# A change to a kernel

A Trainium2 kernel in Tile. Each change is traced through the code before it is run; then its result is given, and at the end why.

## The inputs

From the reference program:

~~~python
D_MODEL = 2048
BATCH = 1
SEQ = 256
DEPTH = 2
N_A_LAYERS = DEPTH // 2
N_B_LAYERS = DEPTH - N_A_LAYERS
CHUNK = 128
A_WIDTH = D_MODEL
A_GROUPS = 8
A_GROUP_DIM = A_WIDTH // A_GROUPS
HEAD_DIM = 64
N_Q_HEADS = D_MODEL // HEAD_DIM
N_KV_HEADS = 4
Q_PER_KV = N_Q_HEADS // N_KV_HEADS
WINDOW = 128
ROPE_THETA = 10000.0
D_FF = 4 * D_MODEL
LN_EPS = 1e-5
DEEPNORM_ALPHA = (2.0 * DEPTH) ** 0.25
DEEPNORM_BETA = (8.0 * DEPTH) ** -0.25
kernel_name = "yoco_sgu_swa_sink_deepnorm_trunk"
_drawn_inputs = setup_inputs
def setup_inputs(seed: int = 0) -> dict:
    key = jax.random.key(seed)
    ks = jax.random.split(key, 20)
    f32 = jnp.float32
    def nrm(k, shape, scale):
        return jax.random.normal(k, shape, f32) * scale
    x = jax.random.normal(ks[0], (BATCH, SEQ, D_MODEL), f32)
    a_w_in = nrm(ks[1], (N_A_LAYERS, D_MODEL, 2 * A_WIDTH), D_MODEL ** -0.5)
    a_b_in = nrm(ks[2], (N_A_LAYERS, 2 * A_WIDTH), 0.02)
    a_ln_v_g = 1.0 + nrm(ks[3], (N_A_LAYERS, A_WIDTH), 0.02)
    a_ln_v_b = nrm(ks[4], (N_A_LAYERS, A_WIDTH), 0.02)
    a_w_s = nrm(ks[5], (N_A_LAYERS, A_GROUPS, CHUNK, CHUNK), CHUNK ** -0.5)
    a_b_s = 1.0 + nrm(ks[6], (N_A_LAYERS, A_GROUPS, CHUNK), 0.1)
    a_w_out = nrm(ks[7], (N_A_LAYERS, A_WIDTH, D_MODEL), DEEPNORM_BETA * A_WIDTH ** -0.5)
    w_k = nrm(ks[8], (D_MODEL, N_KV_HEADS * HEAD_DIM), D_MODEL ** -0.5)
    w_v = nrm(ks[9], (D_MODEL, N_KV_HEADS * HEAD_DIM), DEEPNORM_BETA * D_MODEL ** -0.5)
    kv_w = jnp.concatenate([w_k, w_v], axis=-1)
    kv_b = nrm(ks[10], (2 * N_KV_HEADS * HEAD_DIM,), 0.02)
    b_w_q = nrm(ks[11], (N_B_LAYERS, D_MODEL, N_Q_HEADS * HEAD_DIM), D_MODEL ** -0.5)
    b_b_q = nrm(ks[12], (N_B_LAYERS, N_Q_HEADS * HEAD_DIM), 0.02)
    b_sinks = nrm(ks[13], (N_B_LAYERS, N_Q_HEADS), 1.0)
    b_w_o = nrm(ks[14], (N_B_LAYERS, N_Q_HEADS * HEAD_DIM, D_MODEL),
                DEEPNORM_BETA * (N_Q_HEADS * HEAD_DIM) ** -0.5)
    mlp_w_up = nrm(ks[15], (DEPTH, D_MODEL, D_FF), DEEPNORM_BETA * D_MODEL ** -0.5)
    mlp_w_down = nrm(ks[16], (DEPTH, D_FF, D_MODEL), DEEPNORM_BETA * D_FF ** -0.5)
    ln_g = 1.0 + nrm(ks[17], (DEPTH, 2, D_MODEL), 0.02)
    ln_b = nrm(ks[18], (DEPTH, 2, D_MODEL), 0.02)
    return {"x": x, "a_w_in": a_w_in, "a_b_in": a_b_in, "a_ln_v_g": a_ln_v_g,
            "a_ln_v_b": a_ln_v_b, "a_w_s": a_w_s, "a_b_s": a_b_s, "a_w_out": a_w_out,
            "kv_w": kv_w, "kv_b": kv_b, "b_w_q": b_w_q, "b_b_q": b_b_q,
            "b_sinks": b_sinks, "b_w_o": b_w_o, "mlp_w_up": mlp_w_up,
            "mlp_w_down": mlp_w_down, "ln_g": ln_g, "ln_b": ln_b}
def setup_inputs(seed=0):
    import zlib
    import numpy as np
    out = dict(_drawn_inputs(seed))
    spreads = {}
    factors = {'a_b_in': 8.0,
     'a_ln_v_g': 31.234,
     'a_ln_v_b': 31.882,
     'kv_b': 7.821,
     'b_b_q': 64.0,
     'b_sinks': 8.0,
     'a_b_s': 3.63,
     'b_w_q': 2.919}
    for name, (base, spread) in spreads.items():
        noise = np.random.default_rng([zlib.crc32(name.encode()), seed]).standard_normal(out[name].shape)
        drawn = base * np.exp(spread * noise) if base else spread * noise
        out[name] = __import__('jax').numpy.asarray(drawn.astype(out[name].dtype))
    for name, factor in factors.items():
        out[name] = (out[name] * factor).astype(out[name].dtype)
    return out
~~~

## The kernel

This version passes the check below. Parts that the changes do not touch are left out, as marked.

~~~python
from contextlib import ExitStack
from functools import partial
import numpy as np
import concourse.bass as bass
import concourse.tile as tile
from concourse import mybir
from concourse._compat import with_exitstack
from concourse.masks import make_identity
F32 = mybir.dt.float32
F32R = mybir.dt.float32r
AF = mybir.ActivationFunctionType
ALU = mybir.AluOpType
AX = mybir.AxisListType
P = 128
S = 256
NT = S // P
D = 2048
NK = D // P
DFF = 4 * D
CHUNKS = ((1024, 1),) * 7 + ((1024, 0),)
HD = 64
NQH = D // HD
NKV = 4
QPK = NQH // NKV
NG = 8
ALPHA = 4.0 ** 0.25
EPS = 1e-5
NEG = -3.0e38
TILE = 1024
RAW = 4
SLOTS = 5
EXTRA_SLOTS = 4
STATIONARY = (0, 7, 5, 4, 6, 2, 3)
HELD = (0, 2, 3, 4)
SCORES = (3, 5, 7)
FLIPS = (7, 9, 11)
VALUES = (9, 11, 13)
TAIL_LEAD = 6
TAIL_TURNS = (11, 12, 13, 13)
HEAD_LEAD = 8
HEAD_TURNS = (5, 7, 7, 8)
KV_TURNS = (4, 5, 6, 7)
def down_steps(groups, rounds):
    plain = [("plain", (n, i)) for n in range(2 * rounds, 4) for i in range(2 * groups)]
    if not rounds:
        return plain
    steps = []
    for part in (range(4), range(4, 7)):
        steps += [("strassen", (g, o)) for g in range(groups) for o in part]
    every = -(-len(steps) // len(plain))
    out = []
    for i, step in enumerate(steps):
        out.append(step)
        if (i + 1) % every == 0 and plain:
            out.append(plain.pop(0))
    return out + plain
class Weights:
    def __init__(self, tc, pool, wide, tiles, homes, operands):
        self.tc, self.nc, self.pool, self.wide = tc, tc.nc, pool, wide
        self.tiles, self.homes, self.operands = tiles, homes, operands
        self.others = []
        self.later = []
        self.borrowed, self.borrowed_from = [], 0
        self.raw, self.parts, self.held = {}, {}, []
        self.n_raw = self.n_split = self.n_used = 0
        self.free = {"w": SLOTS, "extra": 0}
        self.free_raw = RAW
        self.pairs = []
        self.extra, self.extra_end = None, 0
        self.in_order = False
    def lend(self, pool, end):
        self.extra, self.extra_end = pool, end
        self.free["extra"] = EXTRA_SLOTS
    def borrow(self, tile, first):
        self.borrowed, self.borrowed_from = [(tile[:, i, 0], tile[:, i, 1]) for i in range(4)], first
    def _place(self, n):
        if n >= self.borrowed_from and self.borrowed:
            return "borrowed", *self.borrowed.pop(0)
        for kind, pool, bufs in (("extra", self.extra, EXTRA_SLOTS), ("w", self.pool, SLOTS)):
            left = self.extra_end - n
            if self.free[kind] and (0 < left <= EXTRA_SLOTS or left > 2 * EXTRA_SLOTS
                                    if kind == "extra" else not 0 < left <= EXTRA_SLOTS):
                self.free[kind] -= 1
                return kind, *(pool.tile([P, TILE], F32R, tag=f"w_{part}", bufs=bufs, name=f"w_{part}")
                               for part in ("hi", "lo"))
        return None
    def ahead(self, n_split=None):
        nc = self.nc
        n_split = len(self.operands) if n_split is None else n_split
        while self.n_split < min(n_split, len(self.operands)):
            place = self._place(self.n_split)
            if place is None:
                break
            kind, hi, lo = place
# ... lines 95 to 109 left out
            self.n_split += 1
    def end(self, n):
        self.raw.pop(n)
        if self.homes[n] == "w":
            self.free_raw += 1
            return
        for pair in self.pairs:
            if n in pair[1]:
                pair[2].append(n)
        self.pairs = [pair for pair in self.pairs if len(pair[2]) < 2]
    def pieces(self, n):
        return [slice(0, TILE // 2), slice(TILE // 2, TILE)] if n == 0 else [slice(0, TILE)]
    def load(self, n):
        while self.n_raw < min(n, len(self.tiles)):
            if self.homes[self.n_raw] == "w":
# ... lines 125 to 127 left out
                raw = self.pool.tile([P, TILE], F32, tag="w_raw", bufs=RAW, name="w_raw")
            else:
                if not self.pairs or len(self.pairs[-1][1]) == 2:
                    if len(self.pairs) == 2:
                        break
                    self.pairs.append((self.wide.tile([P, 2, TILE], F32, tag="wide", name="w_wide"),
                                       [], []))
                pair, began, _ = self.pairs[-1]
                raw = pair[:, len(began)]
                began.append(self.n_raw)
            for s in self.pieces(self.n_raw):
                self.dma(raw[:, s], self.tiles[self.n_raw][:, s])
            self.raw[self.n_raw] = raw
            self.n_raw += 1
            if self.others:
                self.dma(*self.others.pop(0))
    def dma(self, out, in_):
        self.tc.keep_in_program_order(self.nc.sync.dma_start(out=out, in_=in_))
    def get(self, ahead=None):
        n = self.n_used
        self.n_used += 1
        self.ahead(None if ahead is None else n + 1 + ahead)
        self.load(len(self.tiles))
        for stages in self.later:
            stages.pop(0)()
        self.later[:] = [stages for stages in self.later if stages]
        hi, lo, kind = self.parts.pop(n)
        self.held.append(kind)
        return hi, lo
    def release(self):
        kind = self.held.pop(0)
        if kind != "borrowed":
            self.free[kind] += 1
@with_exitstack
def trunk(ctx: ExitStack, tc: tile.TileContext, t, out):
    nc = tc.nc
    const = ctx.enter_context(tc.tile_pool(name="const", bufs=1))
    wpool = ctx.enter_context(tc.tile_pool(name="wpool", bufs=1))
    big = ctx.enter_context(tc.tile_pool(name="big", bufs=1))
    bc = ctx.enter_context(tc.tile_pool(name="bc", bufs=2))
    work = ctx.enter_context(tc.tile_pool(name="work", bufs=2))
    small = ctx.enter_context(tc.tile_pool(name="small", bufs=2))
    psum = ctx.enter_context(tc.tile_pool(name="psum", bufs=2, space=bass.MemoryType.PSUM))
    tiles, homes, operands = [], [], []
    ends = {}
    def add_tiles(new):
        for w in new:
            tiles.append(w)
            homes.append("w")
            operands.append((len(tiles) - 1, None, (len(tiles) - 1,)))
    def add_down(width, rounds, down):
        groups = width // 512
        at = {}
        for kind, i in down_steps(groups, rounds):
            if kind == "plain":
                add_tiles([down.pop(0)])
                continue
            g, o = i
            for name in {0: ("B11",), 1: ("B22", "B12"), 5: ("B21",)}.get(o, ()):
                at[g, name] = len(tiles)
                tiles.append(down.pop(0))
                homes.append("wide" if name in ("B11", "B12") else "w")
            b11, b12, b22, b21 = (at.get((g, name)) for name in ("B11", "B12", "B22", "B21"))
            operands.append([(b11, None, ()),
                             (b22, (b11, b12), ()),
                             (b11, (b12, b22), ()),
                             (b12, (b11, b22), (b12, b22)),
                             (b11, None, ()),
                             (b21, (b11, b21), (b21,)),
                             (b11, None, (b11,))][o])
    def tiles_of(name):
        w = t[name]
        return [w[i] for i in range(w.shape[0])]
    for name in ("win_v", "win_u", "wout", "mlp0", "kv", "wq", "wo", "mlp1"):
        if name.startswith("mlp"):
            up, down = tiles_of("up" + name[3:]), tiles_of("down" + name[3:])
            for width, rounds in CHUNKS:
                n_up = width * D // (P * TILE)
                add_tiles(up[:n_up])
                del up[:n_up]
                add_down(width, rounds, down)
        else:
            some = tiles_of(name)
            if name == "wo":
                some = some[0:6] + some[8:14] + some[6:8] + some[14:]
            add_tiles(some)
        ends[name] = len(operands)
    weights = Weights(tc, wpool, bc, tiles, homes, operands)
    ident = const.tile([P, P], F32, name="ident")
    make_identity(nc, ident)
    half = const.tile([P, 1], F32, name="half")
    nc.gpsimd.memset(half, -0.5)
    warm = const.tile([P, 1], F32, name="warm")
    nc.scalar.activation(out=warm, in_=half, func=AF.Gelu)
    zeros = work.tile([P, 512], F32, tag="part", name="zeros")
    nc.vector.memset(zeros, 0.0)
    for n in range(2):
        ps = psum.tile([P, 512], F32, tag="aux", name="ps_w")
        nc.tensor.matmul(out=ps, lhsT=zeros[:, 0:P], rhs=zeros, start=True, stop=True)
    def load_wide(name):
        c = bc.tile([P, D], F32, tag="wide", name=f"b_{name}")
        for s in (slice(0, D // 2), slice(D // 2, D)):
            weights.others.append((c[:, s], t[name][:, s].partition_broadcast(P)))
        return c
    def high(dst_hi, src):
        nc.scalar.copy(out=dst_hi, in_=src)
    def low(dst_lo, src, dst_hi):
        nc.vector.tensor_tensor(out=dst_lo, in0=src, in1=dst_hi.bitcast(F32), op=ALU.subtract)
    def split(dst_hi, dst_lo, src):
        high(dst_hi, src)
        low(dst_lo, src, dst_hi)
    def by_halves(x):
        return lambda k, part, tok: x[:, k, part * S + tok * P:part * S + (tok + 1) * P]
    def by_pairs(x):
        return lambda k, part, tok: x[:, k // 2, part, k % 2 * NT + tok, :]
    def row_steps(stat, apart=None, nk=NK):
        if apart:
            ps = [psum.tile([P, 512], F32, tag=apart, name="ps_r") for tok in range(NT)]
        else:
            both = psum.tile([P, NT, 512], F32, tag="mm", name="ps_r")
            ps = [both[:, tok, :] for tok in range(NT)]
        def step(i, tok, hi, lo):
            for j in range(2):
                k = 2 * i + j
                wh, wl = hi[:, j * 512:(j + 1) * 512], lo[:, j * 512:(j + 1) * 512]
                xh, xl = (stat(k, part, tok) for part in range(2))
                first, last = k == 0, k == nk - 1
                nc.tensor.matmul(out=ps[tok], lhsT=xh, rhs=wh, start=first, stop=False)
                nc.tensor.matmul(out=ps[tok], lhsT=xh, rhs=wl, start=False, stop=False)
                nc.tensor.matmul(out=ps[tok], lhsT=xl, rhs=wh, start=False, stop=last)
        return ps, [partial(step, i) for i in range(nk // 2)]
    def rows_product(stat, nk=NK):
        ps, steps = row_steps(stat, nk=nk)
        for i, step in enumerate(steps):
            hi, lo = weights.get()
            for tok in range(NT):
                step(tok, hi, lo)
            weights.release()
        return ps
    def col_steps(stat, merged=None):
        if merged is None:
            ps = psum.tile([P, 2, 2 * S], F32, tag="mm", name="ps_c")
# ... lines 270 to 291 left out
                    def low():
                        if tok != 0:
                            nc.tensor.matmul(out=ps[:, b, 0:S], lhsT=lo[:, w], rhs=stat[:, k, 0:S],
                                             start=False, stop=False)
                    for half in ((low, high) if last else (high, low)):
                        half()
        return ps, [partial(step, i) for i in range(NK // 4)]
    def cols_product(stat, fillers=None, merged=None):
        ps, steps = col_steps(stat, merged)
        for i, step in enumerate(steps):
            hi, lo = weights.get()
            step(None, hi, lo)
            weights.release()
            if fillers is not None:
                fillers()
        return ps
    turns = []
    def skewed(steps, lead, done=None, turn_at=()):
        held = []
        for i in range(len(steps) + lead):
# ... lines 312 to 325 left out
    def gather_halves(ps, bias=None):
        part = work.tile([P, 2, S], F32, tag="part", name="part")
        if bias is None:
            nc.scalar.copy(out=part, in_=ps[:, :, S:])
        else:
            for b in range(2):
                nc.scalar.activation(out=part[:, b, :], in_=ps[:, b, S:], func=AF.Identity,
                                     bias=bias[:, b:b + 1])
        full = work.tile([P, 2, S], F32, tag="full", name="full")
        nc.vector.tensor_tensor(out=full, in0=ps[:, :, 0:S], in1=part, op=ALU.add)
        return full
    def stats_tile():
        return small.tile([P, NT, 4, 6], F32, tag="stats", name="stats")
    def moments(stats, tok):
        mv = small.tile([P, 2], F32, tag="mv", bufs=4, name="mv")
        nc.vector.bn_aggr(out=mv, in_=stats[:, tok])
        ve = small.tile([P, 1], F32, tag="ve", bufs=4, name="ve")
        nc.vector.tensor_scalar(out=ve, in0=mv[:, 1:2], scalar1=EPS, scalar2=None, op0=ALU.add)
        rstd = small.tile([P, 1], F32, tag="rstd", bufs=4, name="rstd")
        nc.gpsimd.tensor_tensor(out=rstd, in0=ve, in1=half, op=ALU.pow)
        return mv[:, 0:1], rstd
    def norm_rows(acc, stats, g, b, tok, done):
        mu, rstd = moments(stats, tok)
        for q in range(4):
            s = slice(q * 512, (q + 1) * 512)
            a = acc[:, tok, s]
            nc.vector.scalar_tensor_tensor(out=a, in0=a, scalar=mu, in1=g[:, s],
                                           op0=ALU.subtract, op1=ALU.mult)
            nc.vector.scalar_tensor_tensor(out=a, in0=a, scalar=rstd, in1=b[:, s],
                                           op0=ALU.mult, op1=ALU.add)
            done(q)
    def norm_transposed(acc, stats, g, b, xT, tok):
        def turn(q):
            pt = psum.tile([P, 4, P], F32, tag="aux", name="pt")
            for k in range(4):
                kk = slice((4 * q + k) * P, (4 * q + k + 1) * P)
                nc.tensor.transpose(out=pt[:, k, :], in_=acc[:, tok, kk], identity=ident)
            kk = slice(4 * q, 4 * q + 4)
            split(xT[:, kk, tok * P:(tok + 1) * P], xT[:, kk, S + tok * P:S + (tok + 1) * P], pt)
        norm_rows(acc, stats, g, b, tok, lambda q: turns.append(partial(turn, q)))
    def residual(acc, ps, n, stats, scale, toks=range(NT)):
        s = slice(n * 512, (n + 1) * 512)
        for tok in toks:
            nc.vector.scalar_tensor_tensor(out=acc[:, tok, s], in0=acc[:, tok, s], scalar=scale,
                                           in1=ps[tok], op0=ALU.mult, op1=ALU.add)
            if stats is not None:
                nc.vector.bn_stats(out=stats[:, tok, n, :], in_=acc[:, tok, s])
    def last_rows(x, stat, stats, scale, norm, norm_turns=True, ns=(3,), nk=NK):
        ps, steps = {}, []
        for n in ns:
            ps[n], some = row_steps(by_halves(stat), "mm" if n == 3 else "aux", nk)
            steps += some
        def done(i, tok):
            n = ns[i // (nk // 2)]
            if (i + 1) % (nk // 2):
                return
            weights.in_order = weights.in_order or n == ns[-1]
            residual(x, ps[n], n, stats, scale, [tok])
            if n == ns[-1]:
                norm(tok)
        skewed(steps, TAIL_LEAD, done, TAIL_TURNS if norm_turns else ())
    def borrow(tag, first):
        if first < len(operands):
            weights.borrow(big.tile([P, 4, 2, TILE], F32R, tag=tag, name="lent"), first)
    def strassen_steps(hT, groups, n, held, first, scale):
        own = {1: (0, 1, ALU.subtract), 5: (0, 0, ALU.add), 6: (1, 0, ALU.add)}
        banks = {}
        def evict(o, bank):
            if o in own:
                tok, c, op = own[o]
                a = x[:, tok, (n + c) * 512:(n + c + 1) * 512]
                nc.vector.scalar_tensor_tensor(out=a, in0=a, scalar=scale, in1=bank,
                                               op0=ALU.mult, op1=op)
            elif first:
                nc.scalar.copy(out=held[:, HELD.index(o), :], in_=bank)
            else:
                a = held[:, HELD.index(o), :]
                nc.vector.tensor_tensor(out=a, in0=bank, in1=a, op=ALU.add)
            if o == 6 and scale != 1.0:
                a = x[:, 1, (n + 1) * 512:(n + 2) * 512]
                nc.scalar.mul(out=a, in_=a, mul=scale)
        def step(g, o):
            if o not in banks:
                two = psum.tile([P, 2, 512], F32, tag="aux", name="ps_s")
                banks[o], banks[o + 1] = two[:, 0, :], two[:, 1, :]
            hi, lo = weights.get()
            for j in range(2):
                k = 2 * g + j
                wh, wl = hi[:, j * 512:(j + 1) * 512], lo[:, j * 512:(j + 1) * 512]
                xh, xl = (hT[:, k, part, STATIONARY[o], :] for part in range(2))
                start, stop = k == 0, k == 2 * groups - 1
                nc.tensor.matmul(out=banks[o], lhsT=xh, rhs=wh, start=start, stop=False)
                nc.tensor.matmul(out=banks[o], lhsT=xh, rhs=wl, start=False, stop=False)
                nc.tensor.matmul(out=banks[o], lhsT=xl, rhs=wh, start=False, stop=stop)
            weights.release()
            if g == groups - 1:
                evict(o, banks[o])
        return step
    def strassen_end(n, held):
        m1, m5, m7, m6 = (held[:, i, :] for i in range(4))
        (x11, x12), (x21, x22) = ([x[:, tok, (n + c) * 512:(n + c + 1) * 512] for c in range(2)]
                                  for tok in range(NT))
        for out, a, b, op in ((m6, m6, m1, ALU.subtract), (x11, x11, m1, ALU.add),
                              (x21, x21, m6, ALU.subtract), (x21, x21, m7, ALU.add),
                              (m5, m6, m5, ALU.subtract), (x12, x12, m5, ALU.add),
                              (x22, x22, m5, ALU.add), (x22, x22, m7, ALU.subtract)):
            yield partial(nc.vector.tensor_tensor, out=out, in0=a, in1=b, op=op)
    def mlp(x, xT, extra, norm, loads, tags, end):
        stats = stats_tile()
        x_tag, h_tag = tags
        held, ends = None, []
        for fc, (width, rounds) in enumerate(CHUNKS):
            last = fc == len(CHUNKS) - 1
            def act(c, ps):
                part = work.tile([P, 2, S], F32, tag="part", name="part")
                nc.scalar.copy(out=part, in_=ps[:, :, S:])
                full = work.tile([P, 2, S], F32, tag="full", name="full")
                def gather():
                    nc.vector.tensor_tensor(out=full, in0=ps[:, :, 0:S], in1=part, op=ALU.add)
                    if not rounds:
                        nc.vector.scalar_tensor_tensor(out=full, in0=full, scalar=0.0, in1=full,
                                                       op0=ALU.max, op1=ALU.mult)
                if not rounds:
                    hi, lo = (hT[:, 2 * c:2 * c + 2, i * S:(i + 1) * S] for i in range(2))
                    weights.later.append([gather, partial(high, hi, full), partial(low, lo, full, hi)])
                    return
                a = full.rearrange("p b (t q) -> p (b t) q", t=NT)
                his, los = ([hT[:, c, i, h:h + 4] for h in (0, 4)] for i in range(2))
                sums = []
                def square():
                    nc.scalar.activation(out=full, in_=full, func=AF.Relu)
                    nc.scalar.activation(out=full, in_=full, func=AF.Square)
                def add():
                    b = work.tile([P, 4, P], F32, tag="part", name="sums")
                    nc.vector.tensor_tensor(out=b[:, 0:2], in0=a[:, 0:4:3],
                                            in1=a[:, 1:2].to_broadcast([P, 2, P]), op=ALU.subtract)
                    nc.vector.tensor_tensor(out=b[:, 2], in0=a[:, 0], in1=b[:, 1], op=ALU.add)
                    nc.vector.tensor_tensor(out=b[:, 3], in0=b[:, 2], in1=a[:, 2], op=ALU.subtract)
                    high(his[0], a)
                    sums.append(b)
                def both():
                    high(his[1], sums[0])
                    low(los[0], a, his[0])
                    low(los[1], sums[0], his[1])
                weights.later.append([gather, square, add, both])
            c0 = 0
            if last:
                loads()
            if fc == 0:
                c0 = HEAD_LEAD // 4
                heads = [col_steps(xT) for _ in range(c0)]
                skewed([f for _, steps in heads for f in steps], HEAD_LEAD, turn_at=HEAD_TURNS)
            shape = [P, width // 256, 2, 8, P] if rounds else [P, NK, 2 * S]
            hT = big.tile(shape, F32R, tag=h_tag, name="hT")
            stat = by_pairs(hT) if rounds else by_halves(hT)
            scale = ALPHA if fc == 0 else 1.0
            with tc.manual_schedule(engines={mybir.EngineType.DVE, mybir.EngineType.Activation}):
                if fc == 0:
                    for c in range(c0):
                        act(c, heads[c][0])
                for c in range(c0, width // 256):
                    act(c, cols_product(xT))
                    for _ in range(-(-len(ends) // (width // 256 - c))):
                        ends.pop(0)()
                    if c == 2:
                        weights.in_order = False
                if last:
                    borrow(x_tag, end)
                strassen, rows = None, {}
                if rounds:
                    first = held is None
                    if first:
                        held = extra.tile([P, 4, 512], F32, name="held")
                    strassen = strassen_steps(hT, width // 512, 0, held, first, scale)
                for kind, i in down_steps(width // 512, rounds):
                    if kind == "strassen":
                        strassen(*i)
                        continue
                    n, i = i
                    if n >= 2 and last:
                        break
                    if n not in rows:
                        rows[n] = row_steps(stat, nk=width // P)
                    hi, lo = weights.get()
                    for tok in range(NT):
                        rows[n][1][i](tok, hi, lo)
                    weights.release()
                    if i == width // 256 - 1:
                        residual(x, rows[n][0], n, stats if last else None, scale)
                if rounds and not any(r for _, r in CHUNKS[fc + 1:]):
                    ends += strassen_end(0, held)
            if last:
                last_rows(x, hT, stats, scale, partial(norm, stats, hT), end < len(operands), (2, 3),
                          width // P)
    cos = const.tile([P, S], F32, name="cos")
    sin = const.tile([P, S], F32, name="sin")
    bk = const.tile([P, 2], F32, name="bk")
    bq = const.tile([P, NK], F32, name="bq")
    sink = const.tile([P, NQH], F32, name="sink")
    mask = const.tile([P, 2 * P], F32, name="mask")
# ... lines 526 to 530 left out
    x = big.tile([P, NT, D], F32, tag="xa", name="x")
    xT = big.tile([P, NK, 2 * S], F32R, tag="A", name="xT")
    with tc.tile_pool(name="gating", bufs=1) as gp:
        raw = gp.tile([P, NK, S], F32, tag="uT", name="raw")
        for q in range(8):
            for k in ([slice(0, 1), slice(1, 2)] if q == 0 else [slice(2 * q, 2 * q + 2)]):
                weights.dma(raw[:, k, :], t["xT"][:, k, :])
                if k.start == 0:
                    weights.load(1)
                split(xT[:, k, 0:S], xT[:, k, S:], raw[:, k, :])
            weights.ahead(q + 1)
            weights.load(q + 2)
        bv = gp.tile([P, NK, S], F32, tag="uT", name="bv").rearrange("p k s -> p (k s)")
        for n in range(4):
            s = slice(n * 512, (n + 1) * 512)
            weights.others.append((bv[:, s], t["b_in_v"][:, s].partition_broadcast(P)))
        bs = gp.tile([P, NG * P], F32, name="bs")
        wsT = gp.tile([P, NG, P], F32, name="wsT")
        lnv_g = bc.tile([P, D], F32, tag="wide", name="lnv_g")
        lnv_b = bc.tile([P, D], F32, tag="wide", name="lnv_b")
        bu = gp.tile([P, NK], F32, name="bu")
        weights.others.append((wsT, t["w_sT"]))
        for w, name in ((lnv_g, "lnv_g"), (lnv_b, "lnv_b")):
            for s in (slice(0, D // 2), slice(D // 2, D)):
                weights.others.append((w[:, s], t[name][:, s].partition_broadcast(P)))
        weights.others.append((bu, t["b_in_u"]))
        weights.others.append((bs, t["b_s"].partition_broadcast(P)))
        for b in range(NT):
            for s in (slice(0, D // 2), slice(D // 2, D)):
                weights.others.append((x[:, b, s], t["x"][b * P:(b + 1) * P, s]))
        weights.others += [(cos, t["cos"]), (sin, t["sin"]), (bk, t["b_k"]), (bq, t["b_q"]),
                           (sink, t["sinks"].partition_broadcast(P))]
        v = gp.tile([P, NT, D], F32, name="v")
        vstats = stats_tile()
        for n in range(4):
# ... lines 566 to 570 left out
            for tok in range(NT):
                tmp = work.tile([P, 512], F32, tag="part", name="tmp")
# ... lines 573 to 575 left out
        def norm_v():
            for tok in range(NT):
                mu, rstd = moments(vstats, tok)
                for q in range(4):
                    s = slice(q * 512, (q + 1) * 512)
                    nc.vector.scalar_tensor_tensor(out=v[:, tok, s], in0=v[:, tok, s], scalar=mu,
                                                   in1=lnv_g[:, s], op0=ALU.subtract, op1=ALU.mult)
                    nc.vector.scalar_tensor_tensor(out=v[:, tok, s], in0=v[:, tok, s], scalar=rstd,
                                                   in1=lnv_b[:, s], op0=ALU.mult, op1=ALU.add)
        uT = gp.tile([P, NK, S], F32, tag="uT", name="uT")
        yT = big.tile([P, NK, 2 * S], F32R, tag="B", name="yT")
        def gate(g):
            ps = psum.tile([P, 2, NT, P], F32, tag="aux", name="ps_g")
            for b in range(2):
                for c in range(NT):
                    d = (2 * g + b) * P
                    nc.tensor.matmul(out=ps[:, b, c, :], lhsT=v[:, c, d:d + P], rhs=wsT[:, g, :],
                                     start=True, stop=True)
            sg = work.tile([P, 2 * NT, P], F32, tag="part", name="sg")
            nc.vector.tensor_tensor(
                out=sg, in0=ps.rearrange("p b c i -> p (b c) i"),
                in1=bs[:, g * P:(g + 1) * P].unsqueeze(1).to_broadcast([P, 2 * NT, P]), op=ALU.add)
            y = work.tile([P, 2, S], F32, tag="full", name="y")
            nc.vector.tensor_tensor(out=y, in0=sg.rearrange("p (b c) i -> p b (c i)", b=2),
                                    in1=uT[:, 2 * g:2 * g + 2, :], op=ALU.mult)
            split(yT[:, 2 * g:2 * g + 2, 0:S], yT[:, 2 * g:2 * g + 2, S:], y)
        for c in range(NK // 2):
            ps = cols_product(xT)
            full = gather_halves(ps)
            for b in range(2):
                kk = 2 * c + b
                nc.scalar.activation(out=uT[:, kk, :], in_=full[:, b, :], func=AF.Gelu,
                                     bias=bu[:, kk:kk + 1])
            if c == 0:
# ... lines 610 to 613 left out
        gate(7)
    stats = stats_tile()
    g0, b0 = load_wide("ln_g00"), load_wide("ln_b00")
    with tc.tile_pool(name="extra0", bufs=1) as extra:
        weights.lend(extra, ends["mlp0"])
        borrow("A", ends["wout"])
        for n in range(3):
            residual(x, rows_product(by_halves(yT)), n, stats, ALPHA)
        last_rows(x, yT, stats, ALPHA, lambda tok: norm_transposed(x, stats, g0, b0, yT, tok))
        kept = []
        def norm(stats, hT, tok):
            kept[2:] = [hT]
            norm_transposed(x, stats, *kept, tok)
        mlp(x, yT, extra, norm, lambda: kept.extend((load_wide("ln_g01"), load_wide("ln_b01"))),
            ("B", "A"), ends["mlp0"])
        xT = kept[2]
    with tc.tile_pool(name="attn", bufs=2) as attn:
        def rope(full, scale):
            swap = attn.tile([P, 2, S], F32, tag="swap", bufs=1, name="swap")
            for q in range(4):
                src, dst = slice((q ^ 1) * 32, (q ^ 1) * 32 + 32), slice(q * 32, q * 32 + 32)
                if q % 2:
                    nc.vector.tensor_copy(out=swap[dst], in_=full[src])
                else:
                    nc.scalar.copy(out=swap[dst], in_=full[src])
            both = [P, 2, S]
            turned = attn.tile([P, 2, S], F32, tag="turned", bufs=1, name="turned")
            nc.vector.scalar_tensor_tensor(out=turned, in0=full, scalar=scale,
                                           in1=cos.unsqueeze(1).to_broadcast(both),
                                           op0=ALU.mult, op1=ALU.mult)
            nc.vector.tensor_tensor(out=swap, in0=swap, in1=sin.unsqueeze(1).to_broadcast(both),
                                    op=ALU.mult)
            nc.vector.scalar_tensor_tensor(out=turned, in0=swap, scalar=scale, in1=turned,
                                           op0=ALU.mult, op1=ALU.add)
            return turned
        psk, steps = col_steps(xT)
        psv = psum.tile([P, NT, 512], F32, tag="mm", name="ps_v")
        bvv = work.tile([P, 512], F32, tag="part", name="bvv")[:, 0:NKV * HD]
        nc.scalar.dma_start(out=bvv, in_=t["b_v"].partition_broadcast(P))
        def v_step(i, tok, hi, lo):
            for j in range(4):
                k = 4 * i + j
                wh, wl = hi[:, j * 256:(j + 1) * 256], lo[:, j * 256:(j + 1) * 256]
                o = psv[:, tok, 0:256]
                xh = xT[:, k, tok * P:(tok + 1) * P]
                xl = xT[:, k, S + tok * P:S + (tok + 1) * P]
                first, last = k == 0, k == NK - 1
                nc.tensor.matmul(out=o, lhsT=xh, rhs=wh, start=first, stop=False)
                nc.tensor.matmul(out=o, lhsT=xh, rhs=wl, start=False, stop=False)
                nc.tensor.matmul(out=o, lhsT=xl, rhs=wh, start=False, stop=last)
        skewed(steps + [partial(v_step, i) for i in range(NK // 4)], HEAD_LEAD, turn_at=KV_TURNS)
        weights.in_order = False
        kr = rope(gather_halves(psk, bk), 1.0)
        kT = attn.tile([P, 2, NKV, S], F32R, bufs=1, name="kT")
# ... lines 668 to 675 left out
        vv = work.tile([P, NT, NKV, HD], F32, tag="full", name="vv")
        nc.vector.tensor_tensor(out=vv.rearrange("p n g d -> p n (g d)"), in0=psv[:, :, 0:256],
                                in1=bvv.unsqueeze(1).to_broadcast([P, NT, NKV * HD]), op=ALU.add)
        vp = attn.tile([P, NT, NKV, 5, HD], F32R, bufs=1, name="vp")
# ... lines 680 to 683 left out
        nsink = small.tile([P, NQH], F32, bufs=1, name="nsink")
        nc.vector.tensor_scalar(out=nsink, in0=sink, scalar1=-1.0, scalar2=None, op0=ALU.mult)
        oT = big.tile([P, NK, 2 * S], F32R, tag="B", name="oT")
        def attention(g, qT):
            units = [(0, 0, 8, 1), (1, 0, 4, 2), (1, 4, 4, 2)]
            st = {}
            def scores(u):
                n, h0, nh, nb = units[u]
                sc = psum.tile([P, 1024], F32, tag="aux", name="sc")
# ... lines 693 to 699 left out
                p = attn.tile([P, nh, w], F32, tag="p", bufs=3, name="p")
# ... lines 701 to 705 left out
                top = small.tile([P, nh], F32, tag="top", bufs=3, name="top")
# ... lines 707 to 710 left out
                es = small.tile([P, nh], F32, tag="es", bufs=3, name="es")
                nc.vector.tensor_tensor(out=es.rearrange("p (r j) -> p r j", r=2), in0=sk, in1=top2,
                                        op=ALU.add)
                den = small.tile([P, nh], F32, tag="den", bufs=3, name="den")
# ... lines 715 to 718 left out
                rinv = small.tile([P, nh], F32, tag="rinv", bufs=3, name="rinv")
# ... lines 720 to 724 left out
            def flip(u):
                n, h0, nh, nb = units[u]
                p = st["p", u]
                ps = psum.tile([P, 8, P], F32, tag="aux", name="ps_p")
                for i in range(nh):
                    for b in range(nb):
                        nc.tensor.transpose(out=ps[:, i * nb + b, :], in_=p[:, i, b * P:(b + 1) * P],
                                            identity=ident)
                pT = bc.tile([P, 2, 8, P], F32R, tag="wide", name="pT")
                split(pT[:, 0], pT[:, 1], ps)
                st["pT", u] = pT
            def values(u):
# ... lines 737 to 739 left out
                ps = psum.tile([P, 512], F32, tag="aux", name="ps_o")[:, 0:w]
# ... lines 741 to 752 left out
        steps = []
        slot = 0
        def do_steps():
            nonlocal slot
            slot += 1
            for at, step in sorted((s for s in steps if s[0] <= slot), key=lambda s: s[0]):
                step()
            steps[:] = [s for s in steps if s[0] > slot]
        for g in range(NKV):
            qT = attn.tile([P, QPK, S], F32R, tag="qT", bufs=1, name="qT")
            for c in range(2):
                psq = psum.tile([P, 512], F32, tag="mm", name="ps_q")
                ps = cols_product(xT, do_steps, merged=psq)
                q = work.tile([P, 2, S], F32, tag="full", name="q")
                for b in range(2):
# ... lines 768 to 777 left out
            for these in attention(g, qT):
                steps += [(slot + at, step) for at, step in these.items()]
        stats = stats_tile()
        both = [row_steps(by_halves(oT)) for _ in range(2)]
        for n, tiles in ((0, range(6)), (1, range(6)), (0, range(6, 8)), (1, range(6, 8))):
            for i in tiles:
# ... lines 784 to 788 left out
    for n in range(2):
        residual(x, both[n][0], n, stats, ALPHA)
    g0, b0 = load_wide("ln_g10"), load_wide("ln_b10")
    extra = ctx.enter_context(tc.tile_pool(name="extra1", bufs=1))
    weights.lend(extra, ends["mlp1"])
    borrow("A", ends["wo"])
    residual(x, rows_product(by_halves(oT)), 2, stats, ALPHA)
    last_rows(x, oT, stats, ALPHA, lambda tok: norm_transposed(x, stats, g0, b0, oT, tok))
    wide = []
    def norm_out(stats, hT, tok):
        def store(q):
            s = slice(q * 512, (q + 1) * 512)
            nc.sync.dma_start(out=out[tok * P:(tok + 1) * P, s], in_=x[:, tok, s])
        norm_rows(x, stats, *wide, tok, store)
    mlp(x, oT, extra, norm_out, lambda: wide.extend((load_wide("ln_g11"), load_wide("ln_b11"))),
        ("B", "A"), ends["mlp1"])
def row_tiles(w):
    k, n = w.shape
    return w.reshape(k // 256, 2, P, n // 512, 512).transpose(3, 0, 2, 1, 4).reshape(-1, P, TILE)
def col_tiles(w):
    k, n = w.shape
    return w.reshape(k // 512, 4, P, n // 256, 256).transpose(3, 0, 2, 1, 4).reshape(-1, P, TILE)
def down_tiles(w):
    out, at = [], 0
    for width, rounds in CHUNKS:
        c = w[at:at + width].reshape(-1, P, 4, 512)
        at += width
        for kind, i in down_steps(width // 512, rounds):
            if kind == "plain":
                n, k = i
                out.append(c[2 * k:2 * k + 2, :, n])
                continue
            g, o = i
            for r, n in {0: ((0, 0),), 1: ((1, 1), (0, 1)), 5: ((1, 0),)}.get(o, ()):
                out.append(c[4 * g + r:4 * g + 4:2, :, n])
    return np.stack(out).transpose(0, 2, 1, 3).reshape(-1, P, TILE)
def by_partition(v):
    return v.reshape(-1, P).T
def tables():
    f32 = np.float32
    freq = f32(10000.0) ** (-np.arange(0, HD, 2, dtype=f32) / f32(HD))
    ang = np.arange(S, dtype=f32)[:, None] * freq[None, :]
    cos, sin = np.cos(ang).T, np.sin(ang).T
    return np.concatenate([cos] * 4).astype(f32), np.concatenate([-sin, sin] * 2).astype(f32)
def layout(i):
    a = {k: np.asarray(v) for k, v in i.items()}
    x = a["x"][0]
    d = {"x": x, "xT": x.reshape(S, NK, P).transpose(2, 1, 0)}
    d["win_v"], d["win_u"] = row_tiles(a["a_w_in"][0][:, D:]), col_tiles(a["a_w_in"][0][:, :D])
    d["wout"] = row_tiles(a["a_w_out"][0])
    kv, kb = a["kv_w"], NKV * HD
    d["kv"] = np.concatenate([col_tiles(kv[:, :kb]), col_tiles(kv[:, kb:])])
    d["wq"], d["wo"] = col_tiles(a["b_w_q"][0]), row_tiles(a["b_w_o"][0])
    for l in range(2):
        d[f"up{l}"] = col_tiles(a["mlp_w_up"][l])
        d[f"down{l}"] = down_tiles(a["mlp_w_down"][l])
    d["b_in_v"], d["b_in_u"] = a["a_b_in"][:, D:], by_partition(a["a_b_in"][0, :D])
    d["lnv_g"], d["lnv_b"] = a["a_ln_v_g"], a["a_ln_v_b"]
    d["b_s"] = a["a_b_s"].reshape(1, NG * P)
    d["w_sT"] = a["a_w_s"][0].transpose(2, 0, 1)
    g, b = a["ln_g"], a["ln_b"]
    for l in range(2):
# ... lines 851 to 857 left out
def kernel(**inputs):
    import concourse.bacc as bacc
    from concourse.bass_utils import run_bass_kernel_spmd
    arrays = layout(inputs)
    nc = bacc.Bacc("TRN2", target_bir_lowering=False, num_devices=1)
    t = {k: nc.dram_tensor(f"in_{k}", v.shape, mybir.dt.from_np(v.dtype), kind="ExternalInput").ap()
         for k, v in arrays.items()}
    out = nc.dram_tensor("out", (S, D), F32, kind="ExternalOutput").ap()
    with tile.TileContext(nc) as tc:
        trunk(tc, t, out)
    r = run_bass_kernel_spmd(nc, [{f"in_{k}": v for k, v in arrays.items()}], core_ids=[0])
    return r.results[0]["out"].reshape(1, S, D)
~~~

## The check

Each version is built for the chip and then run in the instruction-level simulator with its race detector on. The run must end, and the outputs must be finite and agree with the reference within bounds. A version can fail by a data race, a semaphore race, a deadlock, NaN or inf, wrong values, a read of memory that it has not written, or a refusal by the build. The simulator fills memory that was never written with NaN and refuses most reads of bytes that still belong to an earlier tile. Tile gives a tile its slot at its first write; tiles of one tag take their slots in the order in which the code first writes them, while other ready work may be reordered; a deadlock over slots is found when the kernel is built.

## Change 1, to the kernel above

~~~diff
--- before.py
+++ after.py
@@ -17,7 +17,7 @@
 D = 2048
 NK = D // P
 DFF = 4 * D
-CHUNKS = ((1024, 1),) * 7 + ((1024, 0),)
+CHUNKS = ((1024, 1),) * 7 + ((1024, 0),), ((1024, 1),) * 8
 HD = 64
 NQH = D // HD
 NKV = 4
@@ -40,13 +40,15 @@
 HEAD_LEAD = 8
 HEAD_TURNS = (5, 7, 7, 8)
 KV_TURNS = (4, 5, 6, 7)
-def down_steps(groups, rounds):
+def down_steps(groups, rounds, last):
     plain = [("plain", (n, i)) for n in range(2 * rounds, 4) for i in range(2 * groups)]
     if not rounds:
         return plain
     steps = []
     for part in (range(4), range(4, 7)):
         steps += [("strassen", (g, o)) for g in range(groups) for o in part]
+    if last:
+        return steps + plain
     every = -(-len(steps) // len(plain))
     out = []
     for i, step in enumerate(steps):
@@ -175,10 +177,10 @@
             tiles.append(w)
             homes.append("w")
             operands.append((len(tiles) - 1, None, (len(tiles) - 1,)))
-    def add_down(width, rounds, down):
+    def add_down(width, rounds, last, down):
         groups = width // 512
         at = {}
-        for kind, i in down_steps(groups, rounds):
+        for kind, i in down_steps(groups, rounds, last):
             if kind == "plain":
                 add_tiles([down.pop(0)])
                 continue
@@ -201,11 +203,11 @@
     for name in ("win_v", "win_u", "wout", "mlp0", "kv", "wq", "wo", "mlp1"):
         if name.startswith("mlp"):
             up, down = tiles_of("up" + name[3:]), tiles_of("down" + name[3:])
-            for width, rounds in CHUNKS:
+            for width, rounds in CHUNKS[int(name[3:])]:
                 n_up = width * D // (P * TILE)
                 add_tiles(up[:n_up])
                 del up[:n_up]
-                add_down(width, rounds, down)
+                add_down(width, rounds, not up, down)
         else:
             some = tiles_of(name)
             if name == "wo":
@@ -370,13 +372,18 @@
                                            in1=ps[tok], op0=ALU.mult, op1=ALU.add)
             if stats is not None:
                 nc.vector.bn_stats(out=stats[:, tok, n, :], in_=acc[:, tok, s])
-    def last_rows(x, stat, stats, scale, norm, norm_turns=True, ns=(3,), nk=NK):
+    def last_rows(x, stat, stats, scale, norm, norm_turns=True, ns=(3,), nk=NK, between=()):
         ps, steps = {}, []
+        between = list(between)
         for n in ns:
-            ps[n], some = row_steps(by_halves(stat), "mm" if n == 3 else "aux", nk)
+            ps[n], some = row_steps(stat, "mm" if n == 3 else "aux", nk)
             steps += some
         def done(i, tok):
             n = ns[i // (nk // 2)]
+            if tok == 0 and i:
+                for f in between[:2]:
+                    f()
+                del between[:2]
             if (i + 1) % (nk // 2):
                 return
             weights.in_order = weights.in_order or n == ns[-1]
@@ -421,7 +428,7 @@
             if g == groups - 1:
                 evict(o, banks[o])
         return step
-    def strassen_end(n, held):
+    def strassen_end(n, held, stats):
         m1, m5, m7, m6 = (held[:, i, :] for i in range(4))
         (x11, x12), (x21, x22) = ([x[:, tok, (n + c) * 512:(n + c + 1) * 512] for c in range(2)]
                                   for tok in range(NT))
@@ -430,12 +437,16 @@
                               (m5, m6, m5, ALU.subtract), (x12, x12, m5, ALU.add),
                               (x22, x22, m5, ALU.add), (x22, x22, m7, ALU.subtract)):
             yield partial(nc.vector.tensor_tensor, out=out, in0=a, in1=b, op=op)
-    def mlp(x, xT, extra, norm, loads, tags, end):
+            for full, (tok, c), end in ((x11, (0, 0), m1), (x12, (0, 1), m5), (x21, (1, 0), m7),
+                                        (x22, (1, 1), m7)):
+                if stats is not None and out is full and b is end:
+                    yield partial(nc.vector.bn_stats, out=stats[:, tok, n + c, :], in_=out)
+    def mlp(x, xT, extra, norm, loads, tags, end, chunks):
         stats = stats_tile()
         x_tag, h_tag = tags
         held, ends = None, []
-        for fc, (width, rounds) in enumerate(CHUNKS):
-            last = fc == len(CHUNKS) - 1
+        for fc, (width, rounds) in enumerate(chunks):
+            last = fc == len(chunks) - 1
             def act(c, ps):
                 part = work.tile([P, 2, S], F32, tag="part", name="part")
                 nc.scalar.copy(out=part, in_=ps[:, :, S:])
@@ -469,7 +480,7 @@
                     low(los[1], sums[0], his[1])
                 weights.later.append([gather, square, add, both])
             c0 = 0
-            if last:
+            if last and not rounds:
                 loads()
             if fc == 0:
                 c0 = HEAD_LEAD // 4
@@ -497,7 +508,7 @@
                     if first:
                         held = extra.tile([P, 4, 512], F32, name="held")
                     strassen = strassen_steps(hT, width // 512, 0, held, first, scale)
-                for kind, i in down_steps(width // 512, rounds):
+                for kind, i in down_steps(width // 512, rounds, last):
                     if kind == "strassen":
                         strassen(*i)
                         continue
@@ -512,11 +523,12 @@
                     weights.release()
                     if i == width // 256 - 1:
                         residual(x, rows[n][0], n, stats if last else None, scale)
-                if rounds and not any(r for _, r in CHUNKS[fc + 1:]):
-                    ends += strassen_end(0, held)
+                if rounds and not any(r for _, r in chunks[fc + 1:]):
+                    ends += strassen_end(0, held, stats if last else None)
             if last:
-                last_rows(x, hT, stats, scale, partial(norm, stats, hT), end < len(operands), (2, 3),
-                          width // P)
+                late = [loads, lambda: [weights.dma(*d) for d in weights.others]] if rounds else []
+                last_rows(x, stat, stats, scale, partial(norm, stats, hT), end < len(operands), (2, 3),
+                          width // P, late + ends)
     cos = const.tile([P, S], F32, name="cos")
     sin = const.tile([P, S], F32, name="sin")
     bk = const.tile([P, 2], F32, name="bk")
@@ -619,13 +631,14 @@
         borrow("A", ends["wout"])
         for n in range(3):
             residual(x, rows_product(by_halves(yT)), n, stats, ALPHA)
-        last_rows(x, yT, stats, ALPHA, lambda tok: norm_transposed(x, stats, g0, b0, yT, tok))
+        last_rows(x, by_halves(yT), stats, ALPHA,
+                  lambda tok: norm_transposed(x, stats, g0, b0, yT, tok))
         kept = []
         def norm(stats, hT, tok):
             kept[2:] = [hT]
             norm_transposed(x, stats, *kept, tok)
         mlp(x, yT, extra, norm, lambda: kept.extend((load_wide("ln_g01"), load_wide("ln_b01"))),
-            ("B", "A"), ends["mlp0"])
+            ("B", "A"), ends["mlp0"], CHUNKS[0])
         xT = kept[2]
     with tc.tile_pool(name="attn", bufs=2) as attn:
         def rope(full, scale):
@@ -793,7 +806,8 @@
     weights.lend(extra, ends["mlp1"])
     borrow("A", ends["wo"])
     residual(x, rows_product(by_halves(oT)), 2, stats, ALPHA)
-    last_rows(x, oT, stats, ALPHA, lambda tok: norm_transposed(x, stats, g0, b0, oT, tok))
+    last_rows(x, by_halves(oT), stats, ALPHA,
+              lambda tok: norm_transposed(x, stats, g0, b0, oT, tok))
     wide = []
     def norm_out(stats, hT, tok):
         def store(q):
@@ -801,19 +815,19 @@
             nc.sync.dma_start(out=out[tok * P:(tok + 1) * P, s], in_=x[:, tok, s])
         norm_rows(x, stats, *wide, tok, store)
     mlp(x, oT, extra, norm_out, lambda: wide.extend((load_wide("ln_g11"), load_wide("ln_b11"))),
-        ("B", "A"), ends["mlp1"])
+        ("B", "A"), ends["mlp1"], CHUNKS[1])
 def row_tiles(w):
     k, n = w.shape
     return w.reshape(k // 256, 2, P, n // 512, 512).transpose(3, 0, 2, 1, 4).reshape(-1, P, TILE)
 def col_tiles(w):
     k, n = w.shape
     return w.reshape(k // 512, 4, P, n // 256, 256).transpose(3, 0, 2, 1, 4).reshape(-1, P, TILE)
-def down_tiles(w):
+def down_tiles(w, chunks):
     out, at = [], 0
-    for width, rounds in CHUNKS:
+    for width, rounds in chunks:
         c = w[at:at + width].reshape(-1, P, 4, 512)
         at += width
-        for kind, i in down_steps(width // 512, rounds):
+        for kind, i in down_steps(width // 512, rounds, at == len(w)):
             if kind == "plain":
                 n, k = i
                 out.append(c[2 * k:2 * k + 2, :, n])
@@ -841,7 +855,7 @@
     d["wq"], d["wo"] = col_tiles(a["b_w_q"][0]), row_tiles(a["b_w_o"][0])
     for l in range(2):
         d[f"up{l}"] = col_tiles(a["mlp_w_up"][l])
-        d[f"down{l}"] = down_tiles(a["mlp_w_down"][l])
+        d[f"down{l}"] = down_tiles(a["mlp_w_down"][l], CHUNKS[l])
     d["b_in_v"], d["b_in_u"] = a["a_b_in"][:, D:], by_partition(a["a_b_in"][0, :D])
     d["lnv_g"], d["lnv_b"] = a["a_ln_v_g"], a["a_ln_v_b"]
     d["b_s"] = a["a_b_s"].reshape(1, NG * P)
~~~

### Trace

1. The hunks in order.
 - `CHUNKS` becomes a pair: layer 0 keeps seven (1024,1) and one (1024,0); layer 1 gets eight (1024,1).
 - `down_steps` takes `last` and then returns the strassen steps followed by the plain ones; `add_down`, the `mlp` loop and `down_tiles` pass it.
 - `last_rows` takes a stat function instead of a tile, plus `between`, a list of callables run two at a time from `done`.
 - `strassen_end` takes `stats` and yields `bn_stats` into `stats[:, tok, n + c, :]`.
 - `mlp` takes `chunks`. With rounds in the last chunk, `loads` moves into `late`, which also issues the DMAs of `weights.others` into tag "wide".
 - Callers pass `by_halves(yT)`, `by_halves(oT)`, `CHUNKS[0]`, `CHUNKS[1]`.

2. Do the three users of `down_steps` agree on `last`? `up` has 8192/256 × 2048/512 = 128 tiles and `n_up` = 1024·2048/131072 = 16, so `not up` is true after the eighth `del` only. In `down_tiles`, `at` has already grown by `width`, so `at == len(w)` is true at 8192 only. `mlp` uses `fc == len(chunks) - 1`. All three mark chunk 7. For layer 0 that chunk has rounds 0 and returns `plain` before the test. The host order and the operand order agree.

3. The order in the last chunk of layer 1: groups = 2, so 8 strassen steps (g0 o0..3, g1 o0..3), then 6 (g0 o4..6, g1 o4..6), then plain n=2 i=0..3 and n=3 i=0..3. The loop in `mlp` breaks at the first plain step since `n >= 2 and last`, with all 14 strassen steps done and 8 operands left. `last_rows` with ns (2, 3) and nk = 8 makes 4 + 4 steps. The counts and the order match.

4. Is `hT` complete when the strassen steps read it, now that no plain step lies between? `act(3)` appends four stages; each `get` pops one. Gets 1 to 4 belong to (g0, o0..3) and run gather, square, add, both. Group 0 reads k = 0, 1. Group 1 reads k = 2, 3 first at get 5. The c = 2 stages ran in the four gets of `cols_product` for c = 3. So `both` for c = 3, which writes the last of `hT[:, 3]`, is emitted at get 4, before the matmul of get 5. This closes with exactly no slack.

5. Are the stationary slices of `last_rows` right? `stat` is `by_pairs(hT)`: `x[:, k // 2, part, k % 2 * NT + tok, :]`. `hT` is [P, 4, 2, 8, P], k runs 0..7, the first index 0..3, the fourth 0..3, which is the `a` half written as (b t). For layer 0's last chunk `stat` is `by_halves(hT)`, as before. The two other callers wrap their tiles themselves.

6. PSUM. The pairs (0,1), (2,3), (4,5), (6,7) of `ps_s` rotate over two "aux" slots of two banks each. `last_rows` then takes two "aux" tiles for n=2; their slots come free after the evictions of o=4, 5 and 6, all emitted earlier. Two "mm" tiles for n=3 take the slots of `cols_product` for c = 2, 3, whose `gather` ran in earlier gets. Each bank starts with k == 0, `start=True`. The Trainium skill's PSUM page says that `first_mm` clears the whole bank for the quadrants written; no two groups share a bank here, as each `ps_s` half is 512 fp32 and each `ps_r` is padded to its own slot.

7. Does `between` run completely? `done` fires on `tok == 0 and i`, i = 1..7. The list holds 2 + 12 entries: 8 arithmetic and 4 `bn_stats`. i=1 takes `loads` and the DMA lambda; i=2..7 take the twelve. At i=7, tok 0, the last two run before `norm(0)`, and tok 1 follows. The body of `skewed` is partly left out; the unchanged `done(i, tok)` signature is used as before.

8. Are the statistics taken at the final values? The updates: x11 with m1; x21 with m6 then m7; x12 with m5; x22 with m5 then m7. The filter `out is full and b is end` matches x11/m1, x12/m5, x21/m7, x22/m7, each the last update. `m6, m6, m1` has `out` m6 and does not match. Each object in the tuples is the one bound above, so `is` holds. The stats indices are (0,0), (0,1), (1,0), (1,1); `residual` fills n = 2, 3. All four columns of `stats` exist before `moments`. In layer 0 `ends` is built at fc 6 with None and is emptied in the four turns of fc 7, so `late + ends` is empty there.

9. Is `held` whole when those read it? The last `evict` of o=6 for g=1 precedes `last_rows`. `first` is true at fc 0 only, and scale is 1.0 at fc 7. The operands are all 128-partition SBUF APs of 512 floats on VectorE, the partition start 0 in both inputs, so the quadrant warning of the skill's VectorE page does not apply. Tile orders the VectorE read-after-write pairs.

10. Who writes `g` and `b` of `norm_out`? `loads` makes two "wide" tiles and queues four halves; the lambda issues them. The list is not emptied: does that harm? A later `load` with raw tiles left would pop and repeat a DMA of the same bytes into a tile still in use; Tile orders it as a write against the reads, and the bytes are equal. Older entries of `others` were popped during the hundreds of tile loads before. `*wide` is expanded at i = 7, after the extension at i = 1. This closes.

11. Can the "wide" slots deadlock? Both are held by raw pairs (B11, B12 of g0 and g1). Their last reads are the splits of the o=6 operands, emitted before plain get 0. So the DMAs of i=1 wait only on earlier instructions. Had `loads` stayed at the chunk's start, these tiles would compete with the pairs; `if last and not rounds` avoids that.

12. Weight slots: `extra_end` = `ends["mlp1"]`. The last eight operands: left 8..5 go to "w" (5 slots), left 4..1 to "extra" (4 slots). With lead 6, up to seven are held, which fits 4 + 4. Strassen operands release in turn before. B22 and B21 are consumed at o=3 and o=5, so at most two of four raw slots are held by a group pair. Lines of `ahead` and `load` are left out; the pattern without interleaved plain tiles only shortens the raw lifetimes. `borrow` does nothing, as `end < len(operands)` is false.

13. Space and precision: the last `hT` is 4·2·8·128 floats = 32 KiB per partition, equal to NK·2·S floats; no tag grows. One more Strassen chunk of eight adds rounding of the kind already accepted seven times.

14. No fault remains. The riskiest new access is the read of `hT[:, 3]` at get 5, closed by the fourth stage popped at get 4; next is the `norm_out` read of `wide`, closed by the lambda at i = 1. The forecast is a pass, with the remaining doubt on the left-out lines of `ahead` and `skewed`.

Verdict before the run: it passes the check (chance of passing: 86 in 100).

### Result

The version passed the check. It also gave the right result on a Trainium2 chip.

## Why change 1 passed

A near version deadlocked:

~~~text
DeadlockException: Deadlock detected!
Tile w_wide_16478 (needed by I-16479, InstDMACopy from kernel.py::147) is waiting for a slot of tag 'wide' of pool 'bc' (bufs=2); all of that tag's slots are held by b_ln_b11_16397, b_ln_g11_16396.
Tile ps_c_16706 (needed by I-16712, InstMatmult from kernel.py::292) is waiting for a slot of tag 'mm' of pool 'psum' (bufs=2); all of that tag's slots are held by ps_c_16499, ps_c_16606.
If the tiles on a line above must be live at the same time, raise bufs= for their tag or give some of them another tag.
  line 879, in kernel: with tile.TileContext(nc) as tc:
~~~

From that version to this one:

~~~diff
--- before.py
+++ after.py
@@ -381,5 +381,5 @@
         def done(i, tok):
             n = ns[i // (nk // 2)]
-            if tok == 0 and i >= 2:
+            if tok == 0 and i:
                 for f in between[:2]:
                     f()
@@ -481,5 +481,5 @@
                 weights.later.append([gather, square, add, both])
             c0 = 0
-            if last:
+            if last and not rounds:
                 loads()
             if fc == 0:
@@ -527,6 +527,7 @@
                     ends += strassen_end(0, held, stats if last else None)
             if last:
+                late = [loads, lambda: [weights.dma(*d) for d in weights.others]] if rounds else []
                 last_rows(x, stat, stats, scale, partial(norm, stats, hT), end < len(operands), (2, 3),
-                          width // P, ends)
+                          width // P, late + ends)
     cos = const.tile([P, S], F32, name="cos")
     sin = const.tile([P, S], F32, name="sin")
~~~

The riskiest spot is tag "wide" of pool `bc`, which has two slots. Layer 1's last chunk now has Strassen rounds, so `load` needs `w_wide` pairs (B11, B12 of each group) in that chunk, and `norm_out` needs `b_ln_g11` and `b_ln_b11` until its last row. `if last and not rounds:` keeps `loads` from queuing them at the chunk's start. They are made and sent from `late` at i = 1 of `last_rows`, after the pairs' last readers, the o = 6 operands (`(b11, None, (b11,))`).

The near version called `loads()` at the start under `if last:`. Its message names the result: `w_wide_16478` waits while `b_ln_b11_16397` and `b_ln_g11_16396` hold both slots. They are freed only by the final norm, which needs the blocked product. The `ps_c_16706` wait is likely a consequence: work queued behind the blocked tiles never frees `ps_c_16499` and `ps_c_16606`. That link is not printed.

The 14 entries of `late + ends` (2 + 8 + 4) fit seven calls of two only with `if tok == 0 and i:`; `i >= 2` gives six calls, enough for the near version's 12.

The rule, that same-tag tiles share `bufs` slots until release, is confirmed by the message. The chip run was also right.

The trace in hindsight. Step 11 decided it: "these tiles would compete with the pairs" is what the near version's message shows.

Step 4's "closes with exactly no slack" is false: `get` pops a stage before it returns, so a fifth stage would still be emitted in get 5 ahead of its matmuls; the slack is one get.

Step 12's "at most two of four raw slots" has no support: tiles are loaded in order, B22 of both groups and then B21 of both, so up to four could be live; the guard lines in `load` are left out. Its claim on raw lifetimes is a guess too, and step 7 leans on left-out `skewed`. The pass shows only that none of these led to a fault in this build. Whether `load` ever repeats a queued DMA, step 10's doubt, stays unknown.

To carry over. When a chunk gains tiles of a tag that long-lived tiles also use, list who holds each slot at every first write, and check that the long-lived tiles' first writes come after the last readers of the others.
